# A change to a kernel

A Trainium2 kernel in raw Bass. Each change is traced through the code before it is run; then its result is given, and at the end why.

## The inputs

From the reference program:

~~~python
D_MODEL = 1024
BATCH = 1
SEQ = 512
DEPTH = 1
CHUNK = 64
Q_BLOCK = 128
D_CONV = D_MODEL // 2
CONV_WIDTH = 31
N_DIFF_HEADS = 4
DIFF_HEAD_DIM = 64
VALUE_HEAD_DIM = 2 * DIFF_HEAD_DIM
D_ATTN = N_DIFF_HEADS * VALUE_HEAD_DIM
D_IN = 2 * D_CONV + 3 * D_ATTN
REL_BUCKETS = 32
REL_MAX_DIST = 128
N_EXPERTS = 32
TOP_K = 4
D_FF = D_MODEL
SWIGLU_LIMIT = 7.0
SWIGLU_ALPHA = 1.702
MOE_BLOCK = 128
EPS = 1e-5
kernel_name = "hybrid_conv_diffattn_moe_block"
_drawn_inputs = setup_inputs
def setup_inputs(seed: int = 0) -> dict:
    key = jax.random.key(seed)
    ks = jax.random.split(key, 21)
    f32 = jnp.float32
    def nrm(k, shape, scale):
        return jax.random.normal(k, shape, f32) * scale
    return {
        "x": nrm(ks[0], (BATCH, SEQ, D_MODEL), 1.0),
        "norm_mix_g": 1.0 + nrm(ks[1], (DEPTH, D_MODEL), 0.02),
        "w_in": nrm(ks[2], (DEPTH, D_MODEL, D_IN), D_MODEL ** -0.5),
        "conv_w": nrm(ks[3], (DEPTH, CONV_WIDTH, D_CONV), CONV_WIDTH ** -0.5),
        "conv_b": nrm(ks[4], (DEPTH, D_CONV), 0.01),
        "conv_ln_g": 1.0 + nrm(ks[5], (DEPTH, D_CONV), 0.02),
        "conv_ln_b": nrm(ks[6], (DEPTH, D_CONV), 0.01),
        "q_norm_g": 1.0 + nrm(ks[7], (DEPTH, 2, DIFF_HEAD_DIM), 0.02),
        "k_norm_g": 1.0 + nrm(ks[8], (DEPTH, 2, DIFF_HEAD_DIM), 0.02),
        "lambda_qk": nrm(ks[9], (DEPTH, 4, DIFF_HEAD_DIM), 0.1),
        "subln_g": 1.0 + nrm(ks[10], (DEPTH, VALUE_HEAD_DIM), 0.02),
        "rel_bias": nrm(ks[11], (REL_BUCKETS, N_DIFF_HEADS), 0.5),
        "w_out": nrm(ks[12], (DEPTH, D_CONV + D_ATTN, D_MODEL), (D_CONV + D_ATTN) ** -0.5),
        "norm_ffn_g": 1.0 + nrm(ks[13], (DEPTH, D_MODEL), 0.02),
        "router_w": nrm(ks[14], (DEPTH, D_MODEL, N_EXPERTS), D_MODEL ** -0.5),
        "router_b": nrm(ks[15], (DEPTH, N_EXPERTS), 0.01),
        "w_gate_up": nrm(ks[16], (DEPTH, N_EXPERTS, D_MODEL, 2 * D_FF), D_MODEL ** -0.5),
        "b_gate_up": nrm(ks[17], (DEPTH, N_EXPERTS, 2 * D_FF), 0.01),
        "w_down": nrm(ks[18], (DEPTH, N_EXPERTS, D_FF, D_MODEL), D_FF ** -0.5),
        "b_down": nrm(ks[19], (DEPTH, N_EXPERTS, D_MODEL), 0.01),
    }
def setup_inputs(seed=0):
    import zlib
    import numpy as np
    out = dict(_drawn_inputs(seed))
    spreads = {}
    factors = {'conv_b': 3.393, 'conv_ln_b': 3.882, 'router_b': 3.047, 'b_gate_up': 8.0, 'b_down': 8.0}
    for name, (base, spread) in spreads.items():
        noise = np.random.default_rng([zlib.crc32(name.encode()), seed]).standard_normal(out[name].shape)
        drawn = base * np.exp(spread * noise) if base else spread * noise
        out[name] = __import__('jax').numpy.asarray(drawn.astype(out[name].dtype))
    for name, factor in factors.items():
        out[name] = (out[name] * factor).astype(out[name].dtype)
    return out
~~~

## The kernel

This version passes the check below. Parts that the changes do not touch are left out, as marked.

~~~python
import math
from contextlib import ExitStack
import concourse.bass as bass
from concourse import mybir
F32 = mybir.dt.float32
F32R = mybir.dt.float32r
I32 = mybir.dt.int32
U32 = mybir.dt.uint32
ALU = mybir.AluOpType
ACT = mybir.ActivationFunctionType
AX = mybir.AxisListType
P = 128
S, D = 512, 1024
T, KT = S // P, D // P
DC = 512
TAPS = 31
H, DH, DV = 4, 64, 128
BUCKETS, CHUNK = 32, 64
E, TOPK, FF = 32, 4, 1024
LIMIT, ALPHA = 7.0, 1.702
SILU_LIMIT = ALPHA * LIMIT / (1.0 + math.exp(-ALPHA * LIMIT))
EPS = 1e-5
# ... lines 23 to 29 stand in the diff
OVER = 20
FULL_COLS = E + OVER + 4
HALF_COLS = HALVES_N + OVER + 5
FULL_AT, HALF_AT = STATIC + HALVES_N - 1, STATIC - 1
NOWHERE = 1 << 20
REL = S + P
# ... lines 36 to 42 stand in the diff
def bucket_onehot():
    import numpy as np
    half = BUCKETS // 2
# ... lines 46 to 58 left out
def build(nc, x, norm_mix_g, w_in, conv_w, conv_b, conv_ln_g, conv_ln_b, q_norm_g, k_norm_g,
# ... lines 60 to 62 left out
    with ctx:
        base = (nc.sbuf_base + 63) // 64 * 64
        def at(name, shape, dt, offset):
            return nc.alloc_sbuf_tensor_at(name, shape, dt, offset=base + offset)
        def sem(name):
            return ctx.enter_context(nc.semaphore(name))
        ring = at("ring", [P, RING, CW], F32, 0)
        wlo = at("wlo", [P, RING, CW], F32R, 0)
        whi = at("whi", [P, HI, CW], F32R, RING * CW * 4)
# ... lines 72 to 80 left out
        expert_of = at("expert_of", [P, P], F32, c0 + 2560)
# ... lines 82 to 84 left out
        iota_e = at("iota_e", [P, E], F32, c0 + 5248)
# ... lines 86 to 99 left out
        full_e_i = at("full_e_i", [1, FULL_COLS], I32, c0 + 6592)
        full_off = at("full_off", [P, FULL_COLS], F32, c0 + 6816)
        last_pair_i = at("last_pair_i", [1, 1], I32, c0 + 7040)
        half_e = at("half_e", [P, HALF_COLS], F32, c0 + 4608)
        half_e_i = at("half_e_i", [1, HALF_COLS], I32, c0 + 4768)
        half_off = at("half_off", [P, HALF_COLS], F32, c0 + 4928)
        place = at("place", [P, P], F32, c0 + 5504)
        expert_half = at("expert_half", [P, P], F32, c0 + 4096)
        key_row = at("key_row", [P, E], F32, c0 + 3840)
        key_col, upper = vecs[:, 38:39], vecs[:, 39:40]
        slots = at("slots", [P, 12, 2], I32, c0 + 7072)
        FULL_OUT, FULL_IN, HALF_IN, HALF_OUT = 2, 3, 4, 5
        r0 = c0 + 7168
# ... lines 113 to 164 left out
        slot0_i = at("slot0_i", [P, 4], I32, k0 + 4096)
# ... lines 166 to 180 left out
        aT_hi = at("aT_hi", [P, KT, P], F32R, r0 + 28672)
        aT_lo = at("aT_lo", [P, KT, P], F32R, r0 + 32768)
        lin = at("lin", [P, FF], F32, r0 + 40960)
        sig = at("sig", [P, FF], F32, r0 + 45056)
        b_raw = at("b_raw", [P, 2 * FF], F32, 4 * CW * 4)
        b_dn = at("b_dn", [3 * E, D], F32, r0 + 40960)
# ... lines 187 to 194 stand in the diff
        b_split = at("b_split", [P, 2 * FF], F32R, 5 * CW * 4)
        gate_hl = at("gate_hl", [3 * E, T, P], F32R, r0 + 57856)
        psum = ctx.enter_context(nc.psum_tensor("psum", [P, 8 * 512], F32))
        def bank(i, n=1):
            return psum[:, i * 512:(i + n) * 512]
# ... lines 200 to 215 left out
        hi_ready, lo_ready, chunk_used = sem("hi_ready"), sem("lo_ready"), sem("chunk_used")
# ... lines 217 to 238 left out
        list_chosen, list_done, listed = sem("list_chosen"), sem("list_done"), sem("listed")
# ... lines 240 to 243 left out
        xg_cleared, xg_loaded, list_moved, gates_ready, y_scattered, y_free = (
            sem("xg_cleared"), sem("xg_loaded"), sem("list_moved"),
            sem("gates_ready"), sem("y_scattered"), sem("y_free"))
        xg_half_loaded, xg_halfT_done, xT_half_ready = sem("xg_half_loaded"), sem("xg_halfT_done"), sem("xT_half_ready")
        sig_half_ready, aT_half_done, aT_half_ready = sem("sig_half_ready"), sem("aT_half_done"), sem("aT_half_ready")
        xgT_done, xgT_hi, xgT_ready = sem("xgT_done"), sem("xgT_hi"), sem("xgT_ready")
        sel_up_ready, up_done = sem("sel_up_ready"), sem("up_done")
        lin_ready, sig_ready, act_ready = (
            sem("lin_ready"), sem("sig_ready"), sem("act_ready"))
        aT_done, aT_hi_done, aT_ready, y_ready = (
            sem("aT_done"), sem("aT_hi_done"), sem("aT_ready"), sem("y_ready"))
        gd_ready, gdT_done, bias_dn_done, bias_dn_added, bhl_one = (
            sem("gd_ready"), sem("gdT_done"), sem("bias_dn_done"), sem("bias_dn_added"),
            sem("bhl_one"))
# ... lines 258 to 282 left out
        HALVES = (slice(0, S // 2), slice(S // 2, S))
# ... lines 284 to 289 left out
        FRONT_SLOT = [0, 1, 2, 3, 4, 5, 0, 1, 2, 3, 0, 1, 2, 3]
        FRONT_USES = [FRONT_SLOT.count(s) for s in range(RING)]
        def slot(number):
            return (number + FRONT_RING) % RING
        def loads(body, number):
            return (body + number // PER_ITEM + FRONT_USES[slot(number)] + 1) * 16
        def chunk(body, number):
            return body * PER_ITEM + number + N_FRONT
        def pair_of(number):
            return slot(number // 2 * 2) if number % (2 * UP) >= UP and number < 2 * UP else slot(number)
# ... lines 300 to 314 stand in the diff
        @block.sync
        def _(sp):
            for t in range(T):
                sp.dma_start(h1[:, t, :], x[t * P:(t + 1) * P, :]).then_inc(x_loaded[t], 16)
            for c in range(N_FRONT):
                if c == FRONT_RING:
                    sp.wait_ge(brow_evac, H + 1)
                    sp.dma_start(bias_rows.rearrange("h (p c) -> p h c", p=P), rows_st[:, :, :]).then_inc(bias_stored, 16)
                    sp.wait_ge(bias_stored, 16)
# ... lines 324 to 327 left out
                if c < 4:
                    first = (c % 2) * DC + (c // 2) * 256
# ... lines 330 to 347 left out
            def load_down(number, expert, j):
                src = w_down[expert, j * 2 * P:(j + 1) * 2 * P, :].rearrange("(p k) n -> p (k n)", p=P)
                sp.dma_start(ring[:, slot(number), :], src).then_inc(slot_loaded[slot(number)], 16)
# ... lines 351 to 373 left out
            for m in range(8, 2 * UP + DOWN):
# ... lines 375 to 378 left out
                if m == PER_ITEM - 1:
                    sp.wait_ge(bhl_moved, 16)
                if m >= PER_ITEM:
                    sp.wait_ge(chunk_used, chunk(0, m) - PER_ITEM + 1)
                elif m >= FRONT_RING:
                    last = max(c for c in range(N_FRONT) if FRONT_SLOT[c] == slot(m))
                    sp.wait_ge(chunk_used, last + 1)
                load_first(m)
            def up_of(item, expert):
                for k in range(0, UP, 2):
                    sp.wait_ge(chunk_used, up_chunk(item, k + 1) - PER_ITEM + 1)
                    sp.dma_start(ring[:, slot(UP + k):slot(UP + k) + 2, :].rearrange("p k n -> p (k n)"),
                                 w_gate_up[bass.ds(expert, 1) if not isinstance(expert, int) else slice(expert, expert + 1),
                                           k * P:(k + 2) * P, :]
                                 .rearrange("a (p k) n -> (a p) (k n)", k=2)).then_inc(slot_loaded[slot(UP + k)], 16)
            def down_of(item, expert, first=2 * UP, step=1):
                for j in range(DOWN):
                    n = first + j * step
                    sp.wait_ge(chunk_used, chunk(item, n) - PER_ITEM + 1)
                    sp.dma_start(ring[:, slot(n), :],
                                 w_down[bass.ds(expert, 1), j * 2 * P:(j + 1) * 2 * P, :]
# ... lines 400 to 415 stand in the diff
                e_next = expert_at(half_e_i, p + 1)
                up_of(full(p), e_full)
# ... lines 418 to 424 stand in the diff
            def const(ins):
                nonlocal n
                n += 1
# ... lines 428 to 525 left out
            TOKEN, GATE = slice(0, 1), slice(1, 2)
# ... lines 527 to 529 left out
            def scatter_full(n, place):
# ... lines 531 to 537 left out
            def scatter_half(n):
                pool.wait_ge(y_ready, n + 1)
                pool.sem_inc(pool_passed, 1)
                pool.indirect_dma_start(
                    out=out_halves, out_offset=bass.IndirectOffsetOnAxis(ap=slots[:, HALF_OUT, TOKEN], axis=0),
                    in_=y_half[:, :], in_offset=None, bounds_check=last_half,
# ... lines 544 to 550 stand in the diff
                pool.indirect_dma_start(
                    out=xg_half[:, :], out_offset=None, in_=hn_halves,
                    in_offset=bass.IndirectOffsetOnAxis(ap=slots[:, HALF_IN, TOKEN], axis=0), bounds_check=last_half,
                    oob_is_err=False).then_inc(xg_half_loaded, 16)
            def move_half(p):
                pool.wait_ge(xg_half_loaded, p * 16)
                pool.sem_inc(pool_passed, 1)
                COPY(slots[:, HALF_OUT, TOKEN], slots[:, HALF_IN, TOKEN]).then_inc(list_moved, 1)
                COPY(slots[:, HALF_OUT, GATE].bitcast(F32), slots[:, HALF_IN, GATE].bitcast(F32)).then_inc(list_moved, 1)
# ... lines 560 to 598 stand in the diff
            act.dma_start(tab[:, :], rel_bias).then_inc(tab_loaded, 16)
            act.dma_start(oneh[:, :], onehot).then_inc(tab_loaded, 16)
# ... lines 601 to 604 left out
            for t in range(T):
# ... lines 606 to 608 left out
                nc.scalar.activation(rstd1[:, t:t + 1], ss1[:, t:t + 1], ACT.Sqrt, bias=eps, scale=1.0 / D).then_inc(rstd1_root, 1)
# ... lines 610 to 803 left out
            def hi_item(body, number):
                landed = slot_loaded[pair_of(number) if body > 0 else slot(number)]
                act.wait_ge(landed, loads(body, number))
                act.wait_ge(chunk_used, chunk(body, number) - HI + 1)
                nc.scalar.activation(whi[:, hi_of(number), :], ring[:, slot(number), :], ACT.Copy).then_inc(hi_ready, 1)
# ... lines 809 to 837 left out
            def xgT_half(n, half):
                act.wait_ge(xgT_done, n * 2 + half + 1)
                nc.scalar.activation(xT_hi[:, half * 4:half * 4 + 4, :], bank(6 + half), ACT.Copy).then_inc(xgT_hi, 1)
            def xgT_out(n):
                for half in range(2):
                    xgT_half(n, half)
            def aT_out(n, high=aT_hi):
                for half in range(2):
# ... lines 846 to 862 stand in the diff
                act.wait_ge(chunk_used, passed)
                nc.scalar.activation(whi[:, place, :], ring[:, where, :], ACT.Copy).then_inc(hi_ready, 1)
            def hi_up(p, k):
                before = up_chunk(full(p), k - HI) if k >= HI else down_chunk(full(p) - 2, k + 1)
                high_of((38 + k) % HI, slot(UP + k), pair_of(UP + k), loads(full(p) - 1, UP + k), before + 1)
            def hi_down(p, j):
# ... lines 869 to 875 stand in the diff
            def silu_full(item):
                act.wait_ge(up_done, item + 1)
                if not (isinstance(item, int) and item == 0):
                    act.wait_ge(act_ready, item)
                for part in range(2):
                    cols = slice(part * 512, (part + 1) * 512)
                    nc.scalar.activation(sig[:, cols], bank(2 * part, 2).rearrange("p (f two) -> p two f", two=2)[:, 0, :],
                                         ACT.Silu, scale=ALPHA).then_inc(sig_ready, 1)
            def silu_half(item):
                act.wait_ge(up_done, item + 1)
                act.wait_ge(act_ready, item)
                nc.scalar.activation(sig[:, 0:512], bank(0, 2).rearrange("p (f two) -> p two f", two=2)[:, 0, :],
                                     ACT.Silu, scale=ALPHA).then_inc(sig_half_ready, 1)
            def aT_half_out(p):
                act.wait_ge(aT_half_done, p)
                nc.scalar.activation(aT_half[:, :, :], bank(6), ACT.Copy, scale=1.0 / ALPHA).then_inc(aT_half_ready, 1)
            def gates_high():
                act.wait_ge(gdT_done, 1)
# ... lines 894 to 916 stand in the diff
                y_out(full(p) - 2)
                for k in range(3, 5):
                    hi_up(p, k)
                aT_half_out(p)
                for k in range(5, UP):
                    hi_up(p, k)
# ... lines 923 to 938 stand in the diff
            for k in range(FIRST_HI + 2, UP - 1):
                hi_item(0, k)
            act.wait_ge(b_dn_loaded, 48)
            nc.scalar.activation(b_dhl[:, :], b_dn[:, :], ACT.Copy).then_inc(bias_dn_hi, 1)
            hi_item(0, UP - 1)
            hi_item(0, UP + 0)
            hi_item(0, UP + 1)
            nc.scalar.activation(spare, eps, ACT.Silu)
            act.wait_ge(chunk_used, chunk(0, UP - 1) + 1)
# ... lines 948 to 963 stand in the diff
            def link(ins):
                nonlocal steps
# ... lines 966 to 968 left out
            TT = nc.vector.tensor_tensor
            TS = nc.vector.tensor_scalar
# ... lines 971 to 1245 left out
            def gate_low():
                dve.wait_ge(bias_dn_hi, 2)
                low = slice(E, 2 * E)
                TT(gate_hl[low, :, :], bank(4)[low, :].rearrange("p (t c) -> p t c", t=T),
                   gate_hl[low, :, :].bitcast(F32), ALU.subtract).then_inc(bias_dn_split, 1)
            def add_down_bias(t):
                dve.wait_ge(bias_dn_done, t + 1)
                TT(h1[:, t, :], bank(4, 2), h1[:, t, :], ALU.add).then_inc(bias_dn_added, 1)
            def lo_item(body, number):
                dve.wait_ge(hi_ready, chunk(body, number) + 1)
                TT(wlo[:, slot(number), :], ring[:, slot(number), :], whi[:, hi_of(number), :].bitcast(F32),
                   ALU.subtract).then_inc(lo_ready, 1)
# ... lines 1258 to 1261 left out
            def split_xgT(n):
                for half in range(2):
                    split_half(n, half)
# ... lines 1265 to 1337 left out
            def expert_at(table_i, index):
                return dve.value_load(table_i[0:1, bass.ds(index, 1)], min_val=0, max_val=E - 1)
            def choose_list(b, expert, offset, of_half):
                own = slice(expert, expert + 1) if isinstance(expert, int) else bass.ds(expert, 1)
                where = pos[:, :, own]
                STT(out=listing[b // 2][:, b % 2, :, :], in0=(place_half if of_half else place)[:, :].unsqueeze(1).to_broadcast([P, T, P]),
                    scalar=offset, in1=where.to_broadcast([P, T, P]), op0=ALU.add, op1=ALU.is_equal)
                COPY(told[:, b, :, 1:3], dense_hl[:, :, expert, :] if isinstance(expert, int) else
                     dense_hl[:, :, own, :].rearrange("p t a c -> p t (a c)")).then_inc(list_chosen, 1)
            def list_full(n, to, col):
                dve.wait_ge(list_done, n)
                TS(slots[:, to, 0:1], bank(5)[:, col:col + 1], float(S), None, ALU.add)
                nc.vector.tensor_reduce(out=slots[:, to, 1:2].bitcast(F32), in_=bank(5)[:, col + 1:col + 3], axis=AX.X,
                                        op=ALU.add).then_inc(listed, 1)
            def list_half(n, col):
                dve.wait_ge(list_done, n)
                TS(slots[:, HALF_IN, 0:1], bank(5)[:, col:col + 1], 2.0, upper, ALU.mult, ALU.add)
                nc.vector.tensor_reduce(out=slots[:, HALF_IN, 1:2].bitcast(F32), in_=bank(5)[:, col + 1:col + 3], axis=AX.X,
                                        op=ALU.add).then_inc(listed, 1)
            def split_aT(n, high=aT_hi, low=aT_lo):
                for half in range(2):
                    dve.wait_ge(aT_hi_done, n * 2 + half + 1)
                    STT(out=low[:, half * 4:half * 4 + 4, :], in0=bank(6 + half).rearrange("p (k c) -> p k c", k=4),
                        scalar=1.0 / ALPHA, in1=high[:, half * 4:half * 4 + 4, :].bitcast(F32), op0=ALU.mult,
                        op1=ALU.subtract).then_inc(aT_ready, 1)
            def pick(n, numbers, of):
                if not (isinstance(n, int) and n == 0):
                    dve.wait_ge(up_done, n)
                TS(sel_up[:, :], numbers[:, :], of, None, ALU.is_equal).then_inc(sel_up_ready, 1)
            def clip_full(n, ordinal):
# ... lines 1368 to 1379 left out
            def act_full(n):
                dve.wait_ge(lin_ready, n + 1)
                STT(out=act_sb[:, :], in0=sig[:, :], scalar=SILU_LIMIT, in1=lin[:, :], op0=ALU.min,
                    op1=ALU.mult).then_inc(act_ready, 1)
            def act_half(n):
                dve.wait_ge(lin_ready, n + 1)
                STT(out=act_sb[:, 0:512], in0=sig[:, 0:512], scalar=SILU_LIMIT, in1=lin[:, 0:512], op0=ALU.min,
                    op1=ALU.mult).then_inc(act_ready, 1)
            def lo_of(n, number):
                dve.wait_ge(hi_ready, n + 1)
                TT(wlo[:, slot(number), :], ring[:, slot(number), :], whi[:, n_place(number), :].bitcast(F32),
                   ALU.subtract).then_inc(lo_ready, 1)
            def n_place(number):
                return (number - UP + 38) % HI if number < 2 * UP else (number - 2 * UP + 46) % HI
# ... lines 1394 to 1470 stand in the diff
            places()
            lo_item(0, 6)
            items()
            lo_item(0, 7)
            pick(0, expert_of, iota_e[:, 0:1])
# ... lines 1476 to 1482 left out
            lo_item(0, UP + 1)
            dve.wait_ge(items_ready, 1)
            dve.wait_ge(gd_ready, 1)
# ... lines 1486 to 1500 stand in the diff
            def split_mm(o, s_hi, s_lo, m_hi, m_lo, first, last):
                MM(o, s_hi, m_hi, start=first, stop=False)
                MM(o, s_lo, m_hi, start=False, stop=False)
                return MM(o, s_hi, m_lo, start=False, stop=last)
# ... lines 1505 to 1520 left out
            def block_of(c, o):
                if o == 0 and c > 0:
                    pe.wait_ge(lo_ready, c + 1)
                W_hi, W_lo = whi[:, c % HI, :], wlo[:, FRONT_SLOT[c], :]
                for k in range(KT):
# ... lines 1526 to 1532 left out
                    ins = split_mm(bank(2 * c + o), W_hi[:, wc], W_lo[:, wc], uT_hi[:, k, :], uT_lo[:, k, :],
                                   first=(k == 0), last=(k == KT - 1))
# ... lines 1535 to 1825 left out
            def item_table():
# ... lines 1827 to 1829 left out
                MM(bank(5)[:, 192:193 + OVER], ones[0:96, :], table[:, E + OVER:73], start=True, stop=True).then_inc(sort_step, 1)
# ... lines 1831 to 1836 left out
            def transpose_xg(n):
                pe.wait_ge(xg_loaded, n * 16)
# ... lines 1839 to 1845 stand in the diff
                                                  every_second(xg[:, :], half * 4 + k), ident[:, :])
                    ins.then_inc(xgT_done, 1)
# ... lines 1848 to 1856 left out
            def turn_half(p):
                pe.wait_ge(xg_half_loaded, p * 16)
                for k in range(4):
                    ins = nc.tensor.transpose(bank(7)[:, k * P:(k + 1) * P], every_second(xg_half[:, :], k), ident[:, :])
                ins.then_inc(xg_halfT_done, 1)
            def turn_half_act(n):
                pe.wait_ge(act_ready, n + 1)
                for k in range(4):
                    ins = nc.tensor.transpose(bank(6)[:, k * P:(k + 1) * P], act_pair(k // 2)[:, :, k % 2], ident[:, :])
                ins.then_inc(aT_half_done, 1)
            def use_up(body, number, k):
                pe.wait_ge(lo_ready, chunk(body, number) + 1)
                W_hi, W_lo = whi[:, hi_of(number), :], wlo[:, slot(number), :]
                for o in range(4):
                    cols = slice(o * 512, (o + 1) * 512)
                    ins = split_mm(bank(o), xT_hi[:, k, :], xT_lo[:, k, :], W_hi[:, cols], W_lo[:, cols],
                                   first=(k == 0), last=False)
                ins.then_inc(chunk_used, 1)
            def bias_up(n):
                pe.wait_ge(sel_up_ready, n + 1)
                for o in range(4):
                    rows = slice(2 * E * (o % 2), 2 * E * (o % 2 + 1))
                    cols = slice(o // 2 * 1024, o // 2 * 1024 + 512)
# ... lines 1880 to 1886 left out
            def use_up_half(item, k):
                if k % 2 == 0:
                    pe.wait_ge(slot_loaded[pair_of(UP + k)], loads(item - 1, UP + k))
                x_cols = slice(k // 4 * 64, k // 4 * 64 + 64)
                for o in range(2):
                    for t in range(2):
# ... lines 1893 to 1906 stand in the diff
                pe.wait_ge(lo_ready, n + 1)
                place = (number - UP + 38) % HI if number < 2 * UP else (number - 2 * UP + 46) % HI
                return whi[:, place, :], wlo[:, slot(number), :]
            def use_up_full(p, k):
                W_hi, W_lo = use_full(full_chunk(p, k), UP + k)
                for o in range(4):
                    cols = slice(o * 512, (o + 1) * 512)
                    ins = split_mm(bank(o), xT_hi[:, k, :], xT_lo[:, k, :], W_hi[:, cols], W_lo[:, cols],
                                   first=(k == 0), last=False)
                ins.then_inc(chunk_used, 1)
            def use_down_full(p, j):
                W_hi, W_lo = use_full(full_chunk(p, UP + j), 2 * UP + j)
                for kk in range(2):
                    k = 2 * j + kk
# ... lines 1921 to 1926 stand in the diff
                if t == 0:
                    pe.wait_ge(bias_dn_split, 2)
                    pe.wait_ge(items_ready, 1)
                else:
                    pe.wait_ge(bias_dn_added, t)
# ... lines 1932 to 1934 left out
            def use_down(body, number, j):
                pe.wait_ge(lo_ready, chunk(body, number) + 1)
                W_hi, W_lo = whi[:, hi_of(number), :], wlo[:, slot(number), :]
                for kk in range(2):
                    k = 2 * j + kk
                    for o in range(2):
                        cols = slice(kk * D + o * 512, kk * D + (o + 1) * 512)
                        ins = split_mm(bank(4 + o), aT_hi[:, k, :], aT_lo[:, k, :], W_hi[:, cols], W_lo[:, cols],
                                       first=(k == 0), last=(k == KT - 1))
                ins.then_inc(chunk_used, 1)
            def make_list(n, b, col):
                pe.wait_ge(list_chosen, n)
# ... lines 1947 to 2006 stand in the diff
                n = full(p) + 1
                pe.wait_ge(lin_ready, n)
                pe.wait_ge(xT_half_ready, p + 1)
# ... lines 2010 to 2021 stand in the diff
            for k in range(UP):
                use_up(0, k, k)
# ... lines 2024 to 2032 left out
                if k == 6:
                    transpose_xg(1)
# ... lines 2035 to 2042 stand in the diff
            with pe.Fori(1, last) as p:
                up_full(p)
# ... lines 2045 to 2055 stand in the diff
def kernel(**inputs):
    import numpy as np
    import concourse.bacc as bacc
# ... lines 2059 to 2073 left out
~~~

## The check

Each version is built for the chip and then run in the instruction-level simulator with its race detector on. The run must end, and the outputs must be finite and agree with the reference within bounds. A version can fail by a data race, a semaphore race, a deadlock, NaN or inf, wrong values, a read of memory that it has not written, or a refusal by the build. The simulator fills memory that was never written with NaN and refuses most reads of bytes that still belong to an earlier tile.

## Change 1, to the kernel above

~~~diff
--- before.py
+++ after.py
@@ -23,7 +23,7 @@
 LAMBDA_INIT = 0.8 - 0.6 * math.exp(-0.3 * 0)
 SCALE = DH ** -0.5
 MASKED = -1e30
-STATIC = 3
+STATIC = 2
 HALF_SLOTS = 64
 HALVES_N = 15
 FULLS_N = E - STATIC - HALVES_N
@@ -36,7 +36,7 @@
 CW = 2048
 RING, FRONT_RING, HI = 12, 6, 3
 N_FRONT = 14
-AHEAD = 3
+AHEAD = 2
 PER_ITEM = 12
 UP, DOWN = 8, 4
 PE_TAPS, FIRST_TAPS = 24, 16
@@ -187,8 +187,8 @@
         b_dhl = at("b_dhl", [3 * E, D], F32R, r0 + 32768)
         act_sb = at("act_sb", [P, FF], F32, r0 + 49152)
         y_sb = at("y_sb", [P, D], F32, r0 + 53248)
-        xg_half = at("xg_half", [P, 512], F32, r0)
-        xT_half = at("xT_half", [P, 4, P], F32, r0 + 2048)
+        xg_half = at("xg_half", [P, 512], F32, r0 + 61952)
+        xT_half = at("xT_half", [P, 4, P], F32, r0 + 64000)
         aT_half = at("aT_half", [P, 4, P], F32, r0 + 4096)
         y_half = at("y_half", [P, 512], F32, r0 + 6144)
         b_hl = at("b_hl", [P, 2 * FF], F32R, r0 + 66048)
@@ -300,15 +300,15 @@
         def hi_of(number):
             return (number + N_FRONT) % HI
         def full(p):
-            return 2 * p + 2 if isinstance(p, int) else p * 2 + 2
+            return 2 * p + 1 if isinstance(p, int) else p * 2 + 1
         def half(p):
-            return 2 * p + 1 if isinstance(p, int) else p * 2 + 1
+            return 2 * p if isinstance(p, int) else p * 2
         def up_chunk(item, k):
             return chunk(item - 1, UP + k)
         def down_chunk(item, j):
             return chunk(item, 2 * UP + j)
         def full_chunk(p, n):
-            return p * PER_ITEM + 38 + n
+            return p * PER_ITEM + 26 + n
         FIRST_HI = HI
         consts_total, small_total = [0], [0]
         block = ctx.enter_context(nc.Block())
@@ -400,16 +400,12 @@
                                  .rearrange("a (p k) n -> (a p) (k n)", p=P)).then_inc(slot_loaded[slot(n)], 16)
             def expert_at(table_i, index):
                 return sp.value_load(table_i[0:1, bass.ds(index, 1)], min_val=0, max_val=E - 1)
-            up_of(2, 2)
-            for j in range(DOWN):
-                sp.wait_ge(chunk_used, down_chunk(1, j) - PER_ITEM + 1)
-                load_down(2 * UP + j, 1, j)
             sp.wait_ge(items_ready, 1)
             last = sp.value_load(last_pair_i[0:1, 0:1], min_val=HALVES_N, max_val=HALVES_N + OVER)
             up_of(half(1), expert_at(half_e_i, 1))
             for j in range(DOWN):
-                sp.wait_ge(chunk_used, down_chunk(2, j) - PER_ITEM + 1)
-                load_down(2 * UP + j, 2, j)
+                sp.wait_ge(chunk_used, down_chunk(1, j) - PER_ITEM + 1)
+                load_down(2 * UP + j, 1, j)
             with sp.Fori(1, last) as p:
                 e_full = expert_at(full_e_i, p + FULL_AT)
                 e_half = expert_at(half_e_i, p)
@@ -418,7 +414,11 @@
                 down_of(half(p), e_half)
                 up_of(half(p) + 2, e_next)
                 down_of(full(p), e_full)
-            down_of(half(last), expert_at(half_e_i, last), UP, 2)
+            e_full = expert_at(full_e_i, last + FULL_AT)
+            e_half = expert_at(half_e_i, last)
+            up_of(full(last), e_full)
+            down_of(half(last), e_half)
+            down_of(full(last), e_full, UP, 2)
         @block.gpsimd
         def _(pool):
             n = 0
@@ -544,7 +544,7 @@
                     oob_is_err=False, compute_op=ALU.add).then_inc(y_scattered, 16)
                 landed(n)
             def gather_half(p):
-                pool.wait_ge(listed, 2 if isinstance(p, int) else p * 2 + 2)
+                pool.wait_ge(listed, 2 if isinstance(p, int) else p * 2 + 1)
                 if not isinstance(p, int):
                     pool.wait_ge(xg_halfT_done, p - 1)
                 pool.sem_inc(pool_passed, 1)
@@ -560,39 +560,38 @@
                 pool.wait_ge(list_moved, 2 if isinstance(p, int) else p * 4 - 2)
                 pool.sem_inc(gates_ready, 1)
             def move_full(p):
-                pool.wait_ge(xg_loaded, (p + 2) * 16)
+                pool.wait_ge(xg_loaded, (p + 1) * 16)
                 pool.sem_inc(pool_passed, 1)
                 COPY(slots[:, FULL_OUT, TOKEN], slots[:, FULL_IN, TOKEN]).then_inc(list_moved, 1)
                 COPY(slots[:, FULL_OUT, GATE].bitcast(F32), slots[:, FULL_IN, GATE].bitcast(F32)).then_inc(list_moved, 1)
                 pool.wait_ge(list_moved, p * 4)
                 pool.sem_inc(gates_ready, 1)
             pool.sem_inc(y_free, 1)
-            gather(2, slot0_i[:, 2:3])
             pool.wait_ge(listed, 2)
             pool.sem_inc(gates_ready, 1)
+            gather_half(1)
             for t in range(T):
                 pool.wait_ge(bias_dn_added, t + 1)
                 pool.dma_start(out[t * P:(t + 1) * P, :], h1[:, t, :]).then_inc(out_stored, 16)
             pool.wait_ge(out_stored, 16 * T)
-            gather_half(1)
             last = pool.value_load(last_pair_i[0:1, 0:1], min_val=HALVES_N, max_val=HALVES_N + OVER)
             scatter_full(0, 0)
-            pool.wait_ge(listed, 5)
-            pool.sem_inc(gates_ready, 2)
-            gather(3, slots[:, FULL_IN, TOKEN])
-            scatter_full(1, 1)
+            pool.wait_ge(listed, 4)
+            pool.sem_inc(gates_ready, 1)
+            gather(2, slots[:, FULL_IN, TOKEN])
             move_half(1)
             with pool.Fori(1, last) as p:
                 scatter_full(full(p) - 2, FULL_OUT)
                 move_full(p)
                 gather_half(p + 1)
-                pool.wait_ge(listed, p * 2 + 5)
-                gather(p + 3, slots[:, FULL_IN, TOKEN])
+                pool.wait_ge(listed, p * 2 + 4)
+                gather(p + 2, slots[:, FULL_IN, TOKEN])
                 scatter_half(half(p))
                 move_half(p + 1)
-            scatter_full(half(last) - 1, FULL_OUT)
+            scatter_full(full(last) - 2, FULL_OUT)
+            move_full(last)
             scatter_half(half(last))
-            pool.wait_ge(xg_loaded, last * 16 + 32)
+            scatter_full(full(last), FULL_OUT)
             pool.sem_inc(pool_passed, 1)
         @block.scalar
         def _(act):
@@ -846,17 +845,17 @@
                     act.wait_ge(aT_done, n * 2 + half + 1)
                     nc.scalar.activation(high[:, half * 4:half * 4 + 4, :], bank(6 + half), ACT.Copy,
                                          scale=1.0 / ALPHA).then_inc(aT_hi_done, 1)
-            def y_out(n, place=FULL_OUT):
-                act.wait_ge(chunk_used, down_chunk(n, DOWN - 1) + 1)
+            def y_out(n, place=FULL_OUT, source=4, end=2 * UP + DOWN):
+                act.wait_ge(chunk_used, chunk(n, end))
                 act.wait_ge(gates_ready, n + 1)
                 act.wait_ge(y_free, n + 1)
-                nc.scalar.activation(y_sb[:, :], bank(4, 2), ACT.Copy,
+                nc.scalar.activation(y_sb[:, :], bank(source, 2), ACT.Copy,
                                      scale=slots[:, place, 1:2].bitcast(F32)).then_inc(y_ready, 1)
-            def y_half_out(n, source=4, end=2 * UP + DOWN):
-                act.wait_ge(chunk_used, chunk(n, end))
+            def y_half_out(n):
+                act.wait_ge(chunk_used, chunk(n, 2 * UP + DOWN))
                 act.wait_ge(gates_ready, n + 1)
                 act.wait_ge(y_free, n)
-                nc.scalar.activation(y_half[:, :], bank(source), ACT.Copy,
+                nc.scalar.activation(y_half[:, :], bank(4), ACT.Copy,
                                      scale=slots[:, HALF_OUT, 1:2].bitcast(F32)).then_inc(y_ready, 1)
             def high_of(place, where, landing, arrived, passed):
                 act.wait_ge(slot_loaded[landing], arrived)
@@ -869,7 +868,7 @@
                 if j == HI:
                     before = down_chunk(full(p), 0)
                 elif isinstance(p, int) and p == 0:
-                    before = down_chunk(1, j + 1)
+                    before = down_chunk(0, j + 1)
                 else:
                     before = up_chunk(full(p), UP - HI + j)
                 high_of((46 + j) % HI, slot(2 * UP + j), slot(2 * UP + j), loads(full(p), 2 * UP + j), before + 1)
@@ -894,23 +893,17 @@
                 act.wait_ge(hn_stored, 16 * T)
                 nc.scalar.activation(gate_hl[:, :, :], bank(4)[0:3 * E, :].rearrange("p (t c) -> p t c", t=T),
                                      ACT.Copy).then_inc(bias_dn_hi, 1)
-            def first_steps(b):
-                for k in range(2 if b == 0 else 0, 3):
-                    hi_item(b, UP + k)
-                if b == 0:
-                    gates_high()
-                if b == 1:
-                    y_out(0, 0)
+            def first_step():
+                hi_item(0, UP + 2)
+                gates_high()
                 for k in range(3, UP):
-                    hi_item(b, UP + k)
-                aT_out(b)
+                    hi_item(0, UP + k)
+                aT_out(0)
                 for j in range(2):
-                    hi_item(b, 2 * UP + j)
-                silu_full(b + 1)
-                hi_item(b, 2 * UP + 2)
-                if b == 0:
-                    xgT_out(2)
-                hi_item(b, 2 * UP + 3)
+                    hi_item(0, 2 * UP + j)
+                silu_full(1)
+                for j in range(2, DOWN):
+                    hi_item(0, 2 * UP + j)
             def beside_full(p):
                 for k in range(3):
                     hi_up(p, k)
@@ -923,16 +916,24 @@
                 silu_full(full(p))
             def beside_half(p):
                 if isinstance(p, int) and p == 0:
-                    y_out(1, 1)
+                    y_out(0, 0)
                 else:
                     y_half_out(half(p))
-                aT_out(p + 2)
+                aT_out(p + 1)
                 for j in range(2):
                     hi_down(p, j)
                 silu_half(full(p) + 1)
                 hi_down(p, 2)
-                xgT_out(p + 3)
+                xgT_out(p + 2)
                 hi_down(p, 3)
+            def last_down(p):
+                y_half_out(half(p))
+                aT_out(p + 1)
+                for j in range(DOWN):
+                    place = UP + 2 * j
+                    before = chunk(full(p), UP) if j == HI else up_chunk(full(p), UP - HI + j)
+                    high_of((46 + j) % HI, slot(place), slot(place), loads(full(p), place), before + 1)
+                y_out(full(p), FULL_OUT, 0, UP + DOWN)
             xgT_out(0)
             hi_item(0, FIRST_HI)
             hi_item(0, FIRST_HI + 1)
@@ -948,16 +949,15 @@
             xgT_half(1, 0)
             silu_full(0)
             xgT_half(1, 1)
-            first_steps(0)
-            first_steps(1)
+            first_step()
             beside_half(0)
             act.wait_ge(items_ready, 1)
             last = act.value_load(last_pair_i[0:1, 0:1], min_val=HALVES_N, max_val=HALVES_N + OVER)
             with act.Fori(1, last) as p:
                 beside_full(p)
                 beside_half(p)
-            y_out(half(last) - 1)
-            y_half_out(half(last), 0, UP + DOWN)
+            beside_full(last)
+            last_down(last)
         @block.vector
         def _(dve):
             steps = 0
@@ -1394,77 +1394,71 @@
             def xT_half_out(p):
                 dve.wait_ge(xg_halfT_done, p)
                 COPY(xT_half[:, :, :], bank(7).rearrange("p (k c) -> p k c", k=4)).then_inc(xT_half_ready, 1)
-            def first_steps(b):
-                if b == 1:
-                    lo_item(b, UP + 0)
-                    lo_item(b, UP + 1)
-                    dve.wait_ge(aT_done, 2 * b)
-                if b == 1:
-                    act_full(b)
-                lo_item(b, UP + 2)
-                if b == 0:
-                    act_full(b)
-                    gate_low()
-                    list_full(2, 0, 0)
-                    list_half(2, 4)
-                else:
-                    choose_list(2, 1, 0.0, False)
-                    choose_list(0, 2, 0.0, False)
-                    choose_list(1, expert_at(full_e_i, FULL_AT + 1), full_off[:, FULL_AT + 1:FULL_AT + 2], False)
-                lo_item(b, UP + 3)
-                pick(b + 1, expert_of, iota_e[:, b + 1:b + 2])
+            def first_step():
+                lo_item(0, UP + 2)
+                act_full(0)
+                gate_low()
+                list_full(2, 0, 0)
+                list_half(2, 4)
+                lo_item(0, UP + 3)
+                pick(1, expert_of, iota_e[:, 1:2])
                 for k in range(4, UP):
-                    lo_item(b, UP + k)
-                    if b == 0:
-                        add_down_bias(k - 4)
-                if b == 1:
-                    list_full(5, 1, 0)
-                    list_full(5, FULL_OUT, 4)
-                    list_full(5, FULL_IN, 8)
-                split_aT(b)
-                lo_item(b, 2 * UP + 0)
-                lo_item(b, 2 * UP + 1)
-                clip_full(b + 1, b + 1)
-                lo_item(b, 2 * UP + 2)
-                if b == 0:
-                    split_xgT(2)
-                else:
-                    xT_half_out(1)
-                lo_item(b, 2 * UP + 3)
-            def beside_full(p):
+                    lo_item(0, UP + k)
+                    add_down_bias(k - 4)
+                split_aT(0)
+                lo_item(0, 2 * UP + 0)
+                lo_item(0, 2 * UP + 1)
+                clip_full(1, 1)
+                lo_item(0, 2 * UP + 2)
+                xT_half_out(1)
+                lo_item(0, 2 * UP + 3)
+            def beside_full(p, more=True):
                 for k in range(3):
                     lo_of(full_chunk(p, k), UP + k)
                 pick(full(p), expert_of, full_e[:, bass.ds(p + FULL_AT, 1)])
-                choose_list(1, expert_at(half_e_i, p + 1), half_off[:, bass.ds(p + 1, 1)], True)
-                choose_list(0, expert_at(full_e_i, p + FULL_AT + 1), full_off[:, bass.ds(p + FULL_AT + 1, 1)], False)
+                if more:
+                    choose_list(1, expert_at(half_e_i, p + 1), half_off[:, bass.ds(p + 1, 1)], True)
+                    choose_list(0, expert_at(full_e_i, p + FULL_AT + 1), full_off[:, bass.ds(p + FULL_AT + 1, 1)], False)
                 for k in range(3, UP):
                     lo_of(full_chunk(p, k), UP + k)
-                    if k == 5:
+                    if k == 5 and more:
                         dve.wait_ge(list_moved, p * 4 - 2)
-                        list_half(p * 2 + 5, 0)
-                clip_full(full(p), p + 2)
+                        list_half(p * 2 + 4, 0)
+                clip_full(full(p), p + 1)
                 dve.wait_ge(aT_half_done, p)
                 act_full(full(p))
-                xT_half_out(p + 1)
-                dve.wait_ge(list_moved, p * 4)
-                list_full(p * 2 + 5, FULL_IN, 4)
+                if more:
+                    xT_half_out(p + 1)
+                    dve.wait_ge(list_moved, p * 4)
+                    list_full(p * 2 + 4, FULL_IN, 4)
             def beside_half(p):
                 if isinstance(p, int) and p == 0:
-                    dve.wait_ge(aT_done, 2 * 2)
-                    act_full(2)
+                    dve.wait_ge(aT_done, 2)
+                    act_full(1)
+                    choose_list(2, 1, 0.0, False)
+                    choose_list(0, expert_at(full_e_i, FULL_AT + 1), full_off[:, FULL_AT + 1:FULL_AT + 2], False)
                     dve.wait_ge(numbers_ready, 11)
-                    pick(3, expert_half, half_e[:, 1:2])
+                    pick(2, expert_half, half_e[:, 1:2])
                 else:
                     pick(full(p) + 1, expert_half, half_e[:, bass.ds(p + 1, 1)])
-                split_aT(p + 2)
+                split_aT(p + 1)
+                if isinstance(p, int) and p == 0:
+                    list_full(4, FULL_OUT, 0)
+                    list_full(4, FULL_IN, 4)
                 for j in range(2):
                     lo_of(full_chunk(p, UP + j), 2 * UP + j)
                 clip_half(full(p) + 1, p + 1)
-                dve.wait_ge(aT_done, p * 2 + 6)
+                dve.wait_ge(aT_done, p * 2 + 4)
                 act_half(full(p) + 1)
                 lo_of(full_chunk(p, UP + 2), 2 * UP + 2)
-                split_xgT(p + 3)
+                split_xgT(p + 2)
                 lo_of(full_chunk(p, UP + 3), 2 * UP + 3)
+            def last_down(p):
+                split_aT(p + 1)
+                for j in range(DOWN):
+                    place = slot(UP + 2 * j)
+                    dve.wait_ge(hi_ready, full_chunk(p, UP + j) + 1)
+                    TT(wlo[:, place, :], ring[:, place, :], whi[:, (46 + j) % HI, :].bitcast(F32), ALU.subtract).then_inc(lo_ready, 1)
             lo_item(0, 4)
             order()
             lo_item(0, 5)
@@ -1486,15 +1480,14 @@
             dve.wait_ge(numbers_ready, 12)
             choose_list(0, 0, 0.0, False)
             choose_list(1, expert_at(half_e_i, 1), half_off[:, 1:2], True)
-            first_steps(0)
-            first_steps(1)
+            first_step()
             beside_half(0)
             last = dve.value_load(last_pair_i[0:1, 0:1], min_val=HALVES_N, max_val=HALVES_N + OVER)
             with dve.Fori(1, last) as p:
                 beside_full(p)
                 beside_half(p)
-            dve.wait_ge(aT_half_done, last)
-            TS(aT_half[:, :, :], bank(6).rearrange("p (k c) -> p k c", k=4), 1.0 / ALPHA, None, ALU.mult).then_inc(aT_half_ready, 1)
+            beside_full(last, more=False)
+            last_down(last)
         @block.tensor
         def _(pe):
             MM = nc.tensor.matmul
@@ -1839,7 +1832,7 @@
                 if isinstance(n, int) and n == 1:
                     pe.wait_ge(xgT_ready, 2)
                 else:
-                    pe.wait_ge(aT_ready, n * 2 if not isinstance(n, int) or n > 2 else 2)
+                    pe.wait_ge(aT_ready, n * 2)
                 for half in range(2):
                     for k in range(4):
                         ins = nc.tensor.transpose(bank(6 + half)[:, k * P:(k + 1) * P],
@@ -1893,14 +1886,14 @@
                         ins = MM(bank(o)[t * 64:(t + 1) * 64, :], xT_half[:, k % 4, x_cols],
                                  ring[:, slot(UP + k), (2 * o + t) * 512:(2 * o + t + 1) * 512], start=(k == 0), stop=False)
                 ins.then_inc(chunk_used, 1)
-            def use_down_half(item, j, bank_of=4, first=2 * UP, step=1):
-                number = first + j * step
+            def use_down_half(item, j):
+                number = 2 * UP + j
                 pe.wait_ge(slot_loaded[slot(number)], loads(item, number))
                 for kk in range(2):
                     k = 2 * j + kk
                     a_cols = slice(k % 4 // 2 * 64, k % 4 // 2 * 64 + 64)
                     for t in range(2):
-                        ins = MM(bank(bank_of)[t * 64:(t + 1) * 64, :], aT_half[:, k // 4 * 2 + k % 2, a_cols],
+                        ins = MM(bank(4)[t * 64:(t + 1) * 64, :], aT_half[:, k // 4 * 2 + k % 2, a_cols],
                                  ring[:, slot(number), kk * D + t * 512:kk * D + (t + 1) * 512], start=(k == 0), stop=(k == KT - 1))
                 ins.then_inc(chunk_used, 1)
             def use_full(n, number):
@@ -1921,6 +1914,16 @@
                     for o in range(2):
                         cols = slice(kk * D + o * 512, kk * D + (o + 1) * 512)
                         ins = split_mm(bank(4 + o), aT_hi[:, k, :], aT_lo[:, k, :], W_hi[:, cols], W_lo[:, cols],
+                                       first=(k == 0), last=(k == KT - 1))
+                ins.then_inc(chunk_used, 1)
+            def use_last_down(p, j):
+                pe.wait_ge(lo_ready, full_chunk(p, UP + j) + 1)
+                W_hi, W_lo = whi[:, (46 + j) % HI, :], wlo[:, slot(UP + 2 * j), :]
+                for kk in range(2):
+                    k = 2 * j + kk
+                    for o in range(2):
+                        cols = slice(kk * D + o * 512, kk * D + (o + 1) * 512)
+                        ins = split_mm(bank(o), aT_hi[:, k, :], aT_lo[:, k, :], W_hi[:, cols], W_lo[:, cols],
                                        first=(k == 0), last=(k == KT - 1))
                 ins.then_inc(chunk_used, 1)
             def bias_down(t):
@@ -1947,60 +1950,47 @@
                 for t in range(T):
                     ins = MM(bank(5)[:, col:col + 4], listing[b // 2][:, b % 2, t, :], told[:, b, t, :], start=(t == 0), stop=(t == T - 1))
                 ins.then_inc(list_done, 1)
-            def first_steps(b):
-                pe.wait_ge(lin_ready, b + 1)
+            def first_step():
+                pe.wait_ge(lin_ready, 1)
                 for k in range(UP):
-                    if b == 0 and k == 4:
+                    if k == 4:
                         pe.wait_ge(xgT_ready, 4)
-                    if b == 1 and k == 0:
-                        pe.wait_ge(xgT_ready, 6)
                     if k == 6:
-                        transpose_act(b)
-                    if b == 0 and k == 1:
+                        transpose_act(0)
+                    if k == 1:
                         pe.wait_ge(items_ready, 1)
                         turn_gates()
-                    if b == 0 and k == 2:
+                    if k == 2:
                         make_list(1, 0, 0)
                         make_list(2, 1, 4)
-                    if b == 1 and k == 5:
-                        pe.wait_ge(y_ready, 1)
-                        make_list(3, 2, 0)
-                        make_list(4, 0, 4)
-                        make_list(5, 1, 8)
-                    use_up(b, UP + k, k)
-                    if b == 0 and k == 3:
+                    use_up(0, UP + k, k)
+                    if k == 3:
                         pe.wait_ge(listed, 2)
-                    if b == 0 and 3 <= k < 3 + T:
+                    if 3 <= k < 3 + T:
                         bias_down(k - 3)
-                bias_up(b + 1)
-                if b == 0:
-                    transpose_xg(2)
-                else:
-                    pe.wait_ge(aT_ready, 2 * (b + 1))
-                    turn_half(1)
-                pe.wait_ge(aT_ready, 2 * (b + 1))
-                if b == 0:
-                    pe.wait_ge(bias_dn_added, T)
-                else:
-                    pe.wait_ge(listed, 5)
+                bias_up(1)
+                pe.wait_ge(aT_ready, 2)
+                turn_half(1)
+                pe.wait_ge(bias_dn_added, T)
                 for j in range(DOWN):
-                    use_down(b, 2 * UP + j, j)
-            def up_full(p):
+                    use_down(0, 2 * UP + j, j)
+            def up_full(p, more=True):
                 pe.wait_ge(lin_ready, full(p))
-                pe.wait_ge(xgT_ready, p * 2 + 6)
+                pe.wait_ge(xgT_ready, p * 2 + 4)
                 for k in range(UP):
                     if k == 2:
                         turn_half_act(half(p))
-                    if k == 4:
+                    if k == 4 and more:
                         pe.wait_ge(y_ready, half(p))
-                        make_list(p * 2 + 4, 1, 0)
-                        make_list(p * 2 + 5, 0, 4)
+                        make_list(p * 2 + 3, 1, 0)
+                        make_list(p * 2 + 4, 0, 4)
                     use_up_full(p, k)
                 bias_up(full(p))
-            def down_half(p):
+            def down_half(p, more=True):
+                pe.wait_ge(y_ready, half(p))
                 pe.wait_ge(aT_half_ready, p)
                 for j in range(DOWN):
-                    if j == 2:
+                    if j == 2 and more:
                         turn_half(p + 1)
                     use_down_half(half(p), j)
             def up_half(p):
@@ -2010,12 +2000,16 @@
                 for k in range(UP):
                     if k == 2:
                         transpose_act(full(p))
+                    if k == 3 and isinstance(p, int):
+                        pe.wait_ge(y_ready, 1)
+                        make_list(3, 2, 0)
+                        make_list(4, 0, 4)
                     use_up_half(n, k)
                 bias_half(n)
             def down_full(p):
-                transpose_xg(p + 3)
+                transpose_xg(p + 2)
                 pe.wait_ge(y_ready, full(p))
-                pe.wait_ge(listed, p * 2 + 5)
+                pe.wait_ge(listed, p * 2 + 4)
                 for j in range(DOWN):
                     use_down_full(p, j)
             pe.wait_ge(xgT_ready, 2)
@@ -2035,8 +2029,7 @@
             pe.wait_ge(bhl_moved, 16)
             bias_up(0)
             pe.wait_ge(xgT_ready, 3)
-            first_steps(0)
-            first_steps(1)
+            first_step()
             up_half(0)
             down_full(0)
             last = pe.value_load(last_pair_i[0:1, 0:1], min_val=HALVES_N, max_val=HALVES_N + OVER)
@@ -2045,11 +2038,12 @@
                 down_half(p)
                 up_half(p)
                 down_full(p)
-            turn_half_act(half(last))
-            pe.wait_ge(lin_ready, half(last) + 1)
-            pe.wait_ge(aT_half_ready, last)
+            up_full(last, more=False)
+            down_half(last, more=False)
+            transpose_act(full(last))
+            pe.wait_ge(aT_ready, last * 2 + 4)
             for j in range(DOWN):
-                use_down_half(half(last), j, 0, UP, 2)
+                use_last_down(last, j)
 _INS = ["x", "norm_mix_g", "w_in", "conv_w", "conv_b", "conv_ln_g", "conv_ln_b", "q_norm_g", "k_norm_g",
         "lambda_qk", "subln_g", "rel_bias", "w_out", "norm_ffn_g", "router_w", "router_b",
         "w_gate_up", "b_gate_up", "w_down", "b_down"]
~~~

### Trace

1. Hunks in order.
- STATIC 3→2, so FULLS_N 15, FULL_AT 16, HALF_AT 1. AHEAD 3→2.
- `xg_half` and `xT_half` move to r0+61952 and r0+64000.
- `full(p)`=2p+1, `half(p)`=2p, `full_chunk` base 26.
- sync: one static item fewer; new tail loads.
- gpsimd: `gather_half(1)` moves before the output stores; counts on `listed`, `xg_loaded`, `gates_ready` shift; new tail.
- scalar: `y_out` gains source and end; `first_step`, `last_down`.
- vector: the same regrouping, with `more=False` and a tail in ring slots.
- tensor: `use_last_down` in banks 0 and 1; list 3/4 placement; `y_ready` wait in `down_half`.

2. Item counts. 32 experts are 2 static, 15 halves and 15 fulls. `last` is at least 15. Fori(1,last) runs fulls 1..last-1, and the tail runs full(last), so 15 fulls with no overflow. Halves also reach last. The old loop had last-1 = 14 fulls, matching its FULLS_N. The highest full column is last+FULL_AT = 35+16 = 51 < 56; the highest half column is 35 < 40. Inside.

3. Chunk numbers. chunk(b,n)=12b+n+14. Item 1 up is 22..29, item 0 down 30..33, item 2 up 34..41, item 1 down 42..45, item 3 up 46..53, item 2 down 54..57. High parts are made only for fulls: 34 after item 0's down. `full_chunk(0,8)`=34, and `full_chunk(1,0)`=38, `full_chunk(1,8)`=46. Places (38+k)%3 and (46+j)%3 agree with the count mod 3, since 12p adds nothing.

4. Does any `whi` place get overwritten early? `hi_down(0,j)` is number 34+j; for j<3 the place was used by number 31+j, which is item 0's down j+1. `before = down_chunk(0, j + 1)` = 31+j. `hi_up(1,0)` has predecessor number 35, item 1's down j=1: `down_chunk(full(p) - 2, k + 1)` = down_chunk(1,1). Correct.

5. Tail chunks, p=last. Up is 24p+22..29, half down 24p+30..33, so `use_last_down` makes 24p+34..37. `chunk(full(p), UP)` = 12(2p+1)+22 = 24p+34, right for j=3. `y_out(..., UP + DOWN)` waits for chunk(n,12) = 24p+38, which is four done. For j<3 the predecessor is up 5+j. Correct.

6. Tail ring slots. `down_of(full(last), e_full, UP, 2)` uses n=8,10,12,14, slots 2,4,6,8. It waits for chunk(item,n)-11, the count after up chunk 0,2,4,6 of this item. The half's down uses slots 10,11,0,1. The slot semaphore is slot(n), the pair's even slot, already counting the up loads; `loads(full(p), place)` is one load beyond `loads(full(p)-1, UP+k)`. Vector writes `wlo` at the same slot after `hi_ready`, and PE reads it after `lo_ready` = full_chunk+1. Closed.

7. Start of loads. `up_of(half(1), ...)` is item 2, then item 1's down with expert 1. Then the loop loads item 3 up, item 2 down, item 4 up, item 3 down: the PE order of step 3.

8. Lists. Lists 1,2 use b=0,1. `listed` reaches 2. Lists 3,4 use b=2,0: `choose_list(0,...)` rewrites `listing` after `list_full(2, 0, 0)` has seen `list_done` 2. PE writes bank 5 after `pe.wait_ge(y_ready, 1)`, so `y_out(0, 0)` has read banks 4 and 5, and `listed` 2 was waited. Reads finish at `listed` 4, which `down_full(0)` awaits (p*2+4). For p=1: lists 5,6, `listed` 5 then 6; `gather_half(2)` waits 5, the next gather 6. Matches. In the tail no lists are made, and `down_half` gains `pe.wait_ge(y_ready, half(p))`, covering bank 4 after `y_out(2p-1)`.

9. Gates and slots. `gates_ready`: 1 after `listed` 2, 2 after `listed` 4, move_half(1) makes 3, move_full(1) makes 4. Item n needs n+1. `list_moved` after move_half(p) is 4p-2, after move_full(p) 4p. `move_full(last)` waits for `xg_loaded` (last+1)*16, given by gather(last+1) in the trip p=last-1. The vector engine overwrites HALF_IN after 4p-2 and FULL_IN after 4p. Closed.

10. y counts. `y_free` is 1 plus one per landed scatter, as its printed waits imply (`landed` is left out). y_out(2last+1) needs 2last+2, items 0..2last, and `scatter_half(half(last))` precedes the final scatter. No cycle: y_half_out(2last) needs `y_free` 2last, met before that scatter.

11. Banks 6 and 7. `turn_half(1)` writes bank 7 after `aT_ready` 2; `xT_half_out(1)` drains it, and `up_half(0)` waits `xT_half_ready` 1 before transpose_act(1). transpose_xg(2) waits `aT_ready` 4, made by split_aT(0) and (1). up_full(1) waits `xgT_ready` 6. In the tail, transpose_act follows `aT_half_ready` last for bank 6, and bank 7's last readers were awaited through `xgT_ready`. Banks 0 and 1 are overwritten after `aT_ready` 2last+4; that needs act_ready, behind lin_ready; `clip_full`, which reads the banks, is left out.

12. Deadlock at the start? PE waits for `xg_half_loaded` 16 before item 0's down. Pool issues it after `listed` 2, before any `bias_dn_added` wait. `listed` 2 comes from vector `first_step`, after `gate_low`, whose `bias_dn_hi` 2 comes from `gates_high`. PE makes both lists at k=2. Vector's `xT_half_out(1)` precedes lo_item(0,19), and PE's turn waits for `aT_ready` 2 and `xg_half_loaded` 16. No cycle.

13. Is hn stored before the early `gather_half(1)`? `gates_high` waits `hn_stored` 16*T, then increments `bias_dn_hi`; `gate_low` waits it before `listed`. So yes.

14. Overlap with h1. If h1 starts near r0 (its line is left out), the early gather and turn would hit it at the old addresses; both buffers moved. `aT_half` and `y_half` stay at r0+4096 and r0+6144. `aT_half_out(1)` follows `y_out(1)`, needing `y_free` 2, thus scatter 0, thus `out_stored`. Ordered.

15. New region. 2048+2048 bytes run from 61952 to 66048, exactly to `b_hl`; `gate_hl` ends at 59904. Other tenants are in left-out lines. Rows skipped by `oob_is_err=False` keep older bytes, and whether every byte there was written earlier is also unseen. This stays the open point.

16. act and lin reuse. act_full(1) waits `aT_done` 2; act_half(2) waits 4; clip_full ordinal is p+1: items 0,1,3 give 0,1,2. Picks run 0,1,2,3 with `up_done` n. Consistent.

17. Weighing: every printed count closes, at the start, in the loop and in the tail. The riskiest access is the early gather into r0+61952; its source order closes through `act.wait_ge(hn_stored, 16 * T)` and the new region's end at 66048 fits before `b_hl`, but prior contents and co-tenants are not visible. If it failed, a race there or NaN from skipped rows would come first. The forecast is a pass.

Verdict before the run: it passes the check (chance of passing: 75 in 100).

### Result

The version passed the check. It also gave the right result on a Trainium2 chip.

## Why change 1 passed

A near version read memory that it had not written, or went out of bounds:

~~~text
RuntimeError: Attempt to read data for sbuf tensor h1_92 (id: 49) accessed memory that's potentially conflicting with
  - xg_half_154 (line 66, 
~~~

From that version to this one (the hunks that bear on the fault; 8 others are left out):

~~~diff
--- before.py
+++ after.py
@@ -188,6 +188,6 @@
         act_sb = at("act_sb", [P, FF], F32, r0 + 49152)
         y_sb = at("y_sb", [P, D], F32, r0 + 53248)
-        xg_half = at("xg_half", [P, 512], F32, r0)
-        xT_half = at("xT_half", [P, 4, P], F32, r0 + 2048)
+        xg_half = at("xg_half", [P, 512], F32, r0 + 61952)
+        xT_half = at("xT_half", [P, 4, P], F32, r0 + 64000)
         aT_half = at("aT_half", [P, 4, P], F32, r0 + 4096)
         y_half = at("y_half", [P, 512], F32, r0 + 6144)
~~~

The riskiest edit is the early `gather_half(1)`. It now runs after `listed` reaches 2, ahead of the four stores `pool.dma_start(out[t * P:(t + 1) * P, :], h1[:, t, :])`. In the kernel before the change it followed `pool.wait_ge(out_stored, 16 * T)`, which protected `xg_half` at r0. That wait no longer covers it.

The line that keeps the new order right is `xg_half = at("xg_half", [P, 512], F32, r0 + 61952)`, with `xT_half` at r0 + 64000. Their 4096 bytes end at 66048, where `b_hl` starts.

The near version left `xg_half` at r0. Its message names a read of `h1` meeting `xg_half`, so `h1` covers those bytes. The reader is likely an output store or `add_down_bias`; the message does not say which. Eight other hunks differ and are not printed; the printed hunk alone moves `xg_half` off the bytes that the message names.

`aT_half` and `y_half` may stay low. Their first writes follow `y_out(1)`, which needs `y_free` 2, hence scatter 0, which Pool issues after the `out_stored` wait.

The deciding rule is that a buffer on shared bytes may be written only once the older tenant's last use, read or write, is ordered before that write, unless one instruction reads the old and writes the new in place, as `wlo` over `ring` here. It comes from the code's addresses and waits, and the message confirms the overlap. Damage by the near version on a chip was not run.

The trace in hindsight. The forecast was right. Step 14 decided it: it tied the moved addresses to the gather that now precedes the stores, and showed why `aT_half` and `y_half` could stay. The recount agrees: 15 fulls for `last` of 15, last down chunks 24p+34 to 24p+37, slots 2, 4, 6 and 8, end at 66048. Step 14 rested on the left-out address of `h1`, which the message settles. Step 10 rested on the left-out `landed`, step 11 on the left-out part of `clip_full`, and step 15 on left-out tenants and on the earlier contents of skipped rows. For the simulator and the chip run, the pass settles that none of these broke this version.

To carry over. When a gather into a buffer at a fixed address is moved ahead of a wait for stores, check which older buffer shares its bytes and whether that buffer's last read is still ordered before the write.
